# A change to a kernel

A Trainium2 kernel in raw Bass. Each change is traced through the code before it is run; then its result is given, and at the end why.

## The inputs

From the reference program:

~~~python
D_MODEL = 1024
BATCH = 1
SEQ = 256
DEPTH = 2
N_HEADS = 16
HEAD_DIM = D_MODEL // N_HEADS
D_FF = ((8 * D_MODEL // 3 + 127) // 128) * 128
CONV_WIDTH = 3
CHUNK = 64
Q_BLOCK = 128
N_A_LAYERS = DEPTH // 2
N_B_LAYERS = DEPTH - N_A_LAYERS
RMS_EPS = 1e-6
FORGET_BIAS = 3.0
N_MIXERS = 2
N_ATTN_LAYERS = (DEPTH + 1) // 2
N_REC_LAYERS = DEPTH // 2
HEAD_DIM_2 = 64
N_HEADS_2 = D_MODEL // HEAD_DIM_2
N_KV_HEADS = 2
GROUP = N_HEADS_2 // N_KV_HEADS
ATTN_WIDTH = N_HEADS_2 * HEAD_DIM_2
KV_WIDTH = N_KV_HEADS * HEAD_DIM_2
ATTN_IN = 2 * ATTN_WIDTH + 2 * KV_WIDTH
WINDOW = 128
ATTN_BLOCK = 128
ROPE_THETA = 500000.0
ROPE_DIM = HEAD_DIM_2 // 4
REC_HEADS = 8
REC_KEY_DIM = 128
REC_VALUE_DIM = D_MODEL // REC_HEADS
FORGET_DIM = REC_HEADS * REC_KEY_DIM
REC_WIDTH = REC_HEADS * REC_VALUE_DIM
REC_IN = 2 * FORGET_DIM + 2 * REC_WIDTH
REC_CHUNK = 32
NORM_EPS = 1e-6
_drawn_inputs = setup_inputs
def setup_inputs(seed=0):
    out = dict(first_inputs(seed))
    for name, value in second_inputs(seed + 1).items():
        if name != "x":
            out[name + "_2"] = value
    return out
def setup_inputs(seed=0):
    import zlib
    import numpy as np
    out = dict(_drawn_inputs(seed))
    spreads = {}
    factors = {'pre_norm_w_2': 3.141,
     'post_norm_w_2': 4.831,
     'attn_sinks_2': 5.254,
     'rec_lb_logits_2': 2.802,
     'rec_gnorm_w_2': 27.207,
     'attn_b_out_2': 8.0}
    for name, (base, spread) in spreads.items():
        noise = np.random.default_rng([zlib.crc32(name.encode()), seed]).standard_normal(out[name].shape)
        drawn = base * np.exp(spread * noise) if base else spread * noise
        out[name] = __import__('jax').numpy.asarray(drawn.astype(out[name].dtype))
    for name, factor in factors.items():
        out[name] = (out[name] * factor).astype(out[name].dtype)
    return out
~~~

## The kernel

This version passes the check below. Parts that the changes do not touch are left out, as marked.

~~~python
from contextlib import ExitStack
import numpy as np
import concourse.bass as bass
from concourse import mybir
F32 = mybir.dt.float32
F32R = mybir.dt.float32r
BF16 = mybir.dt.bfloat16
I32 = mybir.dt.int32
I8 = mybir.dt.int8
ALU = mybir.AluOpType
ACT = mybir.ActivationFunctionType
AX = mybir.AxisListType
P = 128
D = 1024
T = 256
# ... lines 16 to 21 stand in the diff
KVW = 128
REC_H = 8
EPS = 1e-6
# ... lines 25 to 30 left out
HL = 3
# ... lines 32 to 38 left out
U0, E0 = {}, {}
# ... lines 40 to 42 left out
    U0[_name], E0[_name] = _u, len(V_FREED)
# ... lines 44 to 52 left out
PV = {}
# ... lines 54 to 59 left out
def build(nc, stream, pvec, post_g, x_in, wf, bf, b_in, b_out, sinks, gnorm, pos, out):
    with ExitStack() as ctx:
        def sb(name, shape, dt=F32):
            return ctx.enter_context(nc.sbuf_tensor(name, shape, dt))
        def sem(name):
            return ctx.enter_context(nc.semaphore(name))
# ... lines 66 to 68 left out
        xT_hi = sb("xT_hi", [P, KT, T], F32R)
        xT_lo = sb("xT_lo", [P, KT, T], F32R)
        oT_hi = sb("oT_hi", [P, KT, T], F32R)
        oT_lo = sb("oT_lo", [P, KT, T], F32R)
        h = sb("h", [P, TT, D])
        hn = sb("hn", [P, TT, D])
        qT = sb("qT", [P, KT, T])
        kT = sb("kT", [P, KT, T])
        vt = sb("vt", [P, TT, D])
        gbc = sb("gbc", [P, D])
        pv = sb("pv", [P, NPV])
        arena = sb("arena", [P, 11264])
        ident = sb("ident", [P, P])
# ... lines 82 to 93 stand in the diff
        sink_bc = sb("sink_bc", [P, H])
        gn_bc = sb("gn_bc", [P, P])
        pos_i = sb("pos_i", [P, TT], I32)
        pos_f = sb("pos_f", [P, TT])
# ... lines 98 to 104 stand in the diff
        esink = sb("esink", [P, H, 2])
        rsum = sb("rsum", [P, 2, H, 2])
        lbv = sb("lbv", [P, 5, KT])
        rst = sb("rst", [P, 6, TT * REC_H])
        psC = ctx.enter_context(nc.psum_tensor("psC", [P, 4, 512], F32))
        psD = ctx.enter_context(nc.psum_tensor("psD", [P, 4, 512], F32))
        psD_rows = psD[:, :, :].rearrange("p (t b) n -> p t (b n)", t=TT)
# ... lines 112 to 114 left out
        unit_done = sem("unit_done")
        chunk_freed_v = sem("chunk_freed_v")
        chunk_freed_s = sem("chunk_freed_s")
        x_loaded = [sem(f"x_loaded{i}") for i in range(TT)]
        pv_loaded = sem("pv_loaded")
        small_loaded = sem("small_loaded")
        gbc_loaded = sem("gbc_loaded")
# ... lines 122 to 132 stand in the diff
        scale_spread = sem("scale_spread")
        scale_copied = sem("scale_copied")
        raw_kept = sem("raw_kept")
        rows_done = sem("rows_done")
        xT_turned = sem("xT_turned")
        xT_hi_done = sem("xT_hi_done")
# ... lines 139 to 145 stand in the diff
        rope = {n: sem(f"rope_{n}") for n in ("arg", "sin", "z", "silu", "applied", "q_turned", "q_copied", "k_turned", "k_copied")}
        ffn = [{n: sem(f"ffn{i}_{n}") for n in ("scaled", "centre", "tap1", "gate", "up", "gelu", "g", "g_hi", "g_lo")} for i in range(2)]
        rec = {n: sem(f"rec_{n}") for n in ("v1", "s1", "silu", "ready", "kdiff", "qdiff", "kexp", "qexp", "kx", "qx", "level", "cross", "crossed",
                                            "picked", "o", "osq", "oss", "oguess", "gated", "turned", "ohi", "olo")}
        stored = sem("stored")
        block = ctx.enter_context(nc.Block())
        def region(at, n):
            return arena[:, at:at + n]
        st_abs = [region(384 * i, 384) for i in range(2)]
        st_exp = [region(768 + 384 * i, 384) for i in range(2)]
        st_keep = [region(1536 + 384 * i, 384) for i in range(3)]
# ... lines 157 to 165 stand in the diff
        xs = region(3584, 1024).rearrange("p (g a t) -> p g a t", g=2, a=2)
        qk_tok = region(2304, 2304).rearrange("p (t w) -> p t w", t=TT)
        kdup = region(4608, 512).rearrange("p (t g r d) -> p t g r d", t=TT, g=2, r=2)
        rtmp = region(5120, 1152).rearrange("p (i n d) -> p i n d", i=4, d=ROPE_HALF)
        bin_bc = region(6272, 1280)
        bout_bc = region(7552, 1024)
        ysb = region(8576, 2048).rearrange("p (t n) -> p t n", t=TT)
        gated_t = region(10624, 512).rearrange("p (b n) -> p b n", b=2)
        cum = region(0, 2048)
# ... lines 175 to 179 left out
        hn_T = hn[:, :, :].rearrange("p t (k n) -> p (t k) n", n=T)
# ... lines 181 to 185 left out
        def bank(e, b):
            return psC[:, 2 * (e % 2) + b, :]
        def unit_hi(u):
# ... lines 189 to 194 stand in the diff
            return ap.rearrange("p (b two m) -> p b two m", two=2, m=m)
# ... lines 196 to 200 left out
        def _(sp):
# ... lines 202 to 209 left out
            with sp.Fori(1, whole) as i:
                for s in range(RAW):
# ... lines 212 to 227 stand in the diff
            fills = [(ident_b, 0.0), (neg_tri, -1.0), (neg_ones, -1.0), (mask_stick, 0.0),
                     (mask_causal, 0.0), (mask_window, 0.0)]
            for t, value in fills:
# ... lines 231 to 237 stand in the diff
                nc.gpsimd.memset(half, 1).then_inc(pool_step, 1)
                done += 1
            pool.wait_ge(pool_step, done)
            def keep(view, op, fill, base, pattern, mult):
                return nc.gpsimd.affine_select(out=view, in_=view, compare_op=op, fill=fill, base=base,
                                               pattern=pattern, channel_multiplier=mult)
            keep(ident_b[:, :], ALU.not_equal, 1.0, 0, [[-1, P]], 1).then_inc(consts_pool, 1)
            keep(mask_level[:, 0, :], ALU.not_equal, 1.0, 0, [[-1, P]], 1).then_inc(consts_pool, 1)
            keep(neg_tri[:, :], ALU.is_ge, 0.0, 0, [[-1, P]], 1).then_inc(consts_pool, 1)
            for a in (0, 256):
                keep(mask_stick[:, a:a + P], ALU.is_gt, NEG, 0, [[1, P]], -1).then_inc(consts_pool, 1)
# ... lines 249 to 255 stand in the diff
                done += 1
            pool.wait_ge(pool_step, done)
            for li, m in enumerate(LEVELS[:7]):
# ... lines 259 to 265 stand in the diff
            pool.dma_start(bin_bc, b_in.partition_broadcast(P)).then_inc(bias_loaded, 16)
            pool.dma_start(bout_bc, b_out.partition_broadcast(P)).then_inc(bias_loaded, 16)
# ... lines 268 to 282 left out
        def _(act):
            steps = [0]
            def settle(ins):
                ins.then_inc(act_step, 1)
                steps[0] += 1
                act.wait_ge(act_step, steps[0])
            nsplit = [0]
            def split_hi(u, slot, raw_slot, loads, peeled):
                act.wait_ge(raw_loaded[raw_slot], 16 * loads)
                if not peeled or u >= HL:
                    act.wait_ge(unit_done, u - HL + 1)
                nc.scalar.activation(w_hi[:, slot, :], raw[:, raw_slot, :], ACT.Copy).then_inc(hi_done, 1)
            def split_to(n):
# ... lines 296 to 330 stand in the diff
                chunk_wait(name, c)
                act.wait_ge(row_scale, TT * n + 2)
                nc.scalar.activation(dst, bank(E0[name] + c, 1), ACT.Copy, scale=st[:, 2 * n, 4, 1:2]).then_inc(chunk_freed_s, 1)
# ... lines 334 to 399 left out
            def softmax_attn(w):
                s = sm[w]
                for i in range(H + 5):
# ... lines 403 to 418 left out
                    if i >= 5 and (i - 4) % 2 and (i - 5) // 2 * 2 + 1 < H:
# ... lines 420 to 423 left out
                        else:
                            act.wait_ge(s["out"], 2 * p + 2)
                            src = psC[:, p % 2, 0:T]
# ... lines 427 to 430 left out
            exp_and_ln()
# ... lines 432 to 438 stand in the diff
            split_to(U0["sb_v"] + 2)
# ... lines 440 to 443 left out
            stick()
# ... lines 445 to 456 stand in the diff
            split_to(U0["fox_v"] + 2)
            act.wait_ge(forget["bias"], 1)
            settle(nc.scalar.activation(ftmp[:, 1, :], ftmp[:, 1, :], ACT.Exp, scale=-1.0))
# ... lines 460 to 464 left out
            softmax_attn(0)
# ... lines 466 to 476 stand in the diff
                nc.scalar.activation(zT[:, k, :], zT[:, k, :], ACT.Silu, bias=col("bz", k)).then_inc(rope["silu"], 1)
            exp_and_ln()
            split_to(U0["at_o"] + 3)
            softmax_attn(1)
# ... lines 481 to 486 stand in the diff
            nc.scalar.activation(lbv[:, 1, :], lbv[:, 1, :], ACT.Ln, bias=1.0).then_inc(rec["s1"], 1)
# ... lines 488 to 541 left out
        def _(dve):
            steps = [0]
            def settle(ins):
                ins.then_inc(dve_step, 1)
                steps[0] += 1
                dve.wait_ge(dve_step, steps[0])
# ... lines 548 to 551 left out
            def split_lo(u, slot, raw_slot):
                dve.wait_ge(hi_done, u + 1)
                V.tensor_tensor(w_lo[:, slot, :], raw[:, raw_slot, :], w_hi[:, slot, :].bitcast(F32),
                                ALU.subtract).then_inc(lo_done, 1)
            def split_to(n):
# ... lines 557 to 570 stand in the diff
                    for k in (2 * b, 2 * b + 1):
                        ins = V.scalar_tensor_tensor(xT_lo[:, k, :], psC[:, xbank(n, b), (k % 2) * T:(k % 2) * T + T], col(gain, k),
                                                     xT_hi[:, k, :].bitcast(F32), ALU.mult, ALU.subtract)
# ... lines 574 to 579 stand in the diff
                    dve.wait_ge(ident_made, 1)
# ... lines 581 to 583 left out
            def pre_spread(n):
                dve.wait_ge(scale_spread, n + 1)
                settle(V.tensor_scalar(scale_row[:, :], psD[:, 0, 0:T], -1.0, None, ALU.mult))
            def post(i):
# ... lines 588 to 605 stand in the diff
                chunk_wait(name, c)
                V.tensor_scalar(dst, bank(E0[name] + c, 0), st[:, 2 * n, 4, 0:1], None, ALU.mult).then_inc(chunk_freed_v, 1)
# ... lines 608 to 610 left out
            def evac_features(name, c, dst, scale=None, signal=None, first=0):
                chunk_wait(name, c)
                for b in range(2):
                    k = 4 * (c - first) + 2 * b
                    src, out_ = along(bank(E0[name] + c, b)), dst[:, k:k + 2, :]
# ... lines 616 to 619 left out
                    if signal is not None and b == 0:
                        ins.then_inc(signal, 1)
# ... lines 622 to 628 stand in the diff
                    dve.wait_ge(unit_done, up_done)
                    for g in range(2):
                        V.tensor_tensor(xs[:, g], along(psC[:, 2 * (e % 2) + g, :]), row_bc, ALU.mult).then_inc(f["scaled"], 1)
# ... lines 632 to 680 left out
            def stick():
                s = sz
                for i in range(H + 5):
# ... lines 684 to 688 left out
                    if 0 <= i - 1 < H:
                        j = i - 1
# ... lines 691 to 698 stand in the diff
                        V.tensor_tensor(oT_lo[:, p, :], psC[:, p % 2, 0:T], oT_hi[:, p, :].bitcast(F32),
                                        ALU.subtract).then_inc(s["olo"], 1)
            def softmax_attn(w):
                s = sm[w]
                for i in range(H + 5):
# ... lines 704 to 721 left out
                    if i >= 5 and (i - 4) % 2 and (i - 5) // 2 * 2 + 1 < H:
                        p = (i - 5) // 2
                        src = psC[:, p % 2, 0:T]
                        if w:
                            dve.wait_ge(s["out"], 2 * p + 2)
                            V.tensor_tensor(gated_t[:, p % 2, :], src, zT[:, p, :], ALU.mult).then_inc(s["gated"], 1)
                            src = gated_t[:, p % 2, :]
                        dve.wait_ge(s["ohi"], p + 1)
                        V.tensor_tensor(oT_lo[:, p, :], src, oT_hi[:, p, :].bitcast(F32), ALU.subtract).then_inc(s["olo"], 1)
            V.memset(ones_row[:, :], 1.0)
# ... lines 732 to 741 stand in the diff
                ins = V.tensor_scalar(ang[:, 0, :, d], pos_f[:, :], float(np.float32(inv_freq[d])), None, ALU.mult)
# ... lines 743 to 772 left out
            split_to(U0["ffn0"] + 2)
# ... lines 774 to 779 stand in the diff
            pre(2, "kv")
            split_to(U0["fox_k"] + 2)
# ... lines 782 to 787 left out
            for k in range(KT):
                dve.wait_ge(xT_hi_done, xt_base(2) + 4 + k + 1)
# ... lines 790 to 807 stand in the diff
            split_to(U0["fox_o"] + 3)
# ... lines 809 to 829 left out
                    ins = V.scalar_tensor_tensor(qk_tok[:, tt, 512 * c:512 * c + 512], bank(E0["at_q"] + c, tt),
                                                 st[:, 8, 4, tt:tt + 1], bin_bc[:, 512 * c:512 * c + 512], ALU.mult, ALU.add)
# ... lines 832 to 907 left out
            for g in range(TT * REC_H):
                ins = V.tensor_tensor_scan(cum[:, P * g:P * g + P], ones_row[:, 0:P], X[0][:, P * g:P * g + P], 0.0,
                                           ALU.mult, ALU.add)
            settle(ins)
# ... lines 912 to 918 stand in the diff
                c4, l4 = level_view(cum, m), level_view(LV, m)
                if li >= 1:
# ... lines 921 to 927 stand in the diff
            def query_side(li):
# ... lines 929 to 967 left out
            for tt in range(TT):
# ... lines 969 to 971 left out
                V.tensor_tensor(X[1][:, rows], psD_rows[:, tt, :], hn[:, tt, :], ALU.mult)
                V.tensor_reduce(rst[:, 0, r], X[0][:, rows].rearrange("p (h v) -> p h v", v=P), AX.X, ALU.add).then_inc(rec["oss"], 1)
# ... lines 974 to 983 stand in the diff
                dve.wait_ge(rec["ohi"], b + 1)
                dst = oT_lo[:, 2 * b:2 * b + 2, :].rearrange("p k t -> p (k t)")
# ... lines 986 to 990 left out
        def _(pe):
            MM = nc.tensor.matmul
            def product3(out, lhs, rhs, start, stop):
                MM(out, lhs[0], rhs[0], start=start, stop=False, skip_group_check=True)
                MM(out, lhs[0], rhs[1], start=False, stop=False, skip_group_check=True)
                return MM(out, lhs[1], rhs[0], start=False, stop=stop, skip_group_check=True)
            def turn(n):
# ... lines 998 to 1005 stand in the diff
                pe.wait_ge(diag_made, TT * (n + 1))
# ... lines 1007 to 1009 left out
            def x_wait(n, half):
                pe.wait_ge(xT_lo_done, xt_base(n) + 2 * half + 2)
            def wait_banks(e):
                if e >= 2:
                    pe.wait_ge(chunk_freed_v, V_FREED[e - 2])
                    pe.wait_ge(chunk_freed_s, S_FREED[e - 2])
            def features_half(u, uslot, e, half, xt):
                hi = w_hi[:, uslot, :].rearrange("p (k n) -> p k n", k=4)
                lo = w_lo[:, uslot, :].rearrange("p (k n) -> p k n", k=4)
                pe.wait_ge(lo_done, u + 1)
                for a in range(4):
                    out = psC[:, 2 * (e % 2) + a // 2, (a % 2) * T:(a % 2) * T + T]
                    for k in range(4):
                        kk_ = 4 * half + k
                        ins = product3(out, (hi[:, k, a * P:a * P + P], lo[:, k, a * P:a * P + P]),
                                       (xt[0][:, kk_, :], xt[1][:, kk_, :]), start=(kk_ == 0 and a % 2 == 0),
                                       stop=(kk_ == KT - 1))
                ins.then_inc(unit_done, 1)
            def features(name, n, xt, pre_n=None):
                for c in range(n):
                    e = E0[name] + c
                    wait_banks(e)
                    for half in range(2):
                        u = U0[name] + 2 * c + half
                        if pre_n is not None and c == 0:
                            x_wait(pre_n, half)
                        features_half(u, u % HL, e, half, xt)
                    if pre_n is not None and c == 0:
                        spread_scales(pre_n)
# ... lines 1039 to 1076 left out
            def conv_ffn(layer):
# ... lines 1078 to 1080 left out
                def down(d, u, uslot, par, first, last):
# ... lines 1082 to 1085 left out
                    for tt in range(TT):
                        for c in range(2):
                            for k in range(2):
                                ins = product3(psD[:, 2 * tt + c, :],
# ... lines 1090 to 1097 stand in the diff
                    if j >= 2:
                        pe.wait_ge(f["scaled"], 2 * (j - 1))
# ... lines 1100 to 1121 left out
                u = u0 + 3 * NJ - 1
# ... lines 1123 to 1128 stand in the diff
                    if i < H:
# ... lines 1130 to 1134 left out
                        MM(z[:, 0:T], kT[p0:p0 + DH, k, 0:P], qT[p0:p0 + DH, k, :], start=False, stop=False, skip_group_check=True)
                        MM(z[:, T:384], kT[p0:p0 + DH, k, P:T], qT[p0:p0 + DH, k, P:T], start=False, stop=False,
# ... lines 1137 to 1147 stand in the diff
                        if j % 2 == 0 and j >= 4:
                            pe.wait_ge(s["olo"], j // 2 - 1)
# ... lines 1150 to 1155 left out
            def softmax_attn(w):
                s = sm[w]
                for i in range(H + 4):
                    if i < H:
                        p0, k = DH * (i % 2), i // 2
                        kk_ = i // 8 if w else k
                        if i >= 2:
                            pe.wait_ge(s["exp"], i - 1)
                        z = psD[:, i % 2, :]
# ... lines 1165 to 1172 stand in the diff
                    if 0 <= i - 2 < H:
# ... lines 1174 to 1192 left out
            pe.wait_ge(sz["olo"], H // 2)
            gather("sb_o", ot)
# ... lines 1195 to 1210 stand in the diff
            pe.wait_ge(chunk_freed_v, V_FREED[E0["fox_q"] + 1])
            pe.wait_ge(chunk_freed_s, S_FREED[E0["fox_q"] + 1])
# ... lines 1213 to 1301 left out
            for tt in range(TT):
                pe.wait_ge(rec["gated"], tt + 1)
                for k in range(KT):
                    at = (k % 2) * T + tt * P
                    nc.tensor.transpose(psC[:, k // 2, at:at + P], X[1][:, tt * D + k * P:tt * D + k * P + P],
# ... lines 1307 to 1315 stand in the diff
    n = w.shape[1] // 512
    return np.ascontiguousarray(w.reshape(2, 4, P, n, 512).transpose(3, 0, 2, 1, 4)).reshape(2 * n, P, UNIT)
def ffn_units(up, down):
    cols = np.stack([up[:, :FF].reshape(D, NJ, 256), up[:, FF:].reshape(D, NJ, 256)], axis=2)
# ... lines 1320 to 1362 left out
~~~

## The check

Each version is built for the chip and then run in the instruction-level simulator with its race detector on. The run must end, and the outputs must be finite and agree with the reference within bounds. A version can fail by a data race, a semaphore race, a deadlock, NaN or inf, wrong values, a read of memory that it has not written, or a refusal by the build. The simulator fills memory that was never written with NaN and refuses most reads of bytes that still belong to an earlier tile. The race detector takes semaphore waits and drains, with what follows from them, as order. Queue order serves between TensorE's matmuls and transposes, except in the row-tile case below; on another engine it does not order a compute instruction's write after an earlier compute instruction's read, whatever the distance. It also counts as data races, when nothing orders them, two engines on one PSUM bank and 32-partition quadrant, reads included; two matmuls from different row tiles of one tiling mode into one bank and quadrant; and two Pool instructions in which different Q7 cores both read or both write the same 16 partitions, the cores being counted from each operand's start partition. A wait on an engine's compute instruction covers its earlier compute instructions. Most reads of SBUF or PSUM bytes last written under another tensor's name are refused, padding included.

## Change 1, to the kernel above

~~~diff
--- before.py
+++ after.py
@@ -16,6 +16,7 @@
 TT = T // P
 KT = D // P
 H = 16
+F2 = 48
 DH = D // H
 FF = 2816
 NJ = FF // 256
@@ -82,12 +83,13 @@
         ident_b = sb("ident_b", [P, P], BF16)
         neg_tri = sb("neg_tri", [P, P])
         neg_ones = sb("neg_ones", [P, P])
+        neg_tri_r = sb("neg_tri_r", [P, P], F32R)
+        neg_ones_r = sb("neg_ones_r", [P, P], F32R)
         mask_stick = sb("mask_stick", [P, 384], BF16)
         mask_causal = sb("mask_causal", [P, 384], BF16)
         mask_window = sb("mask_window", [P, 384], BF16)
         mask_level = sb("mask_level", [P, 8, P], I8)
-        wf_sb = sb("wf_sb", [P, KT, H])
-        bf_sb = sb("bf_sb", [H, 1])
+        bf_sb = sb("bf_sb", [F2, 1])
         ones_row = sb("ones_row", [P, T])
         scale_diag = sb("scale_diag", [P, T])
         scale_row = sb("scale_row", [P, T])
@@ -98,7 +100,7 @@
         ang = sb("ang", [P, 4, TT, ROPE_HALF])
         cosin = sb("cosin", [P, 2, TT, ROPE_HALF])
         eps_t = sb("eps_t", [P, 1])
-        st = sb("st", [P, 12, 6, TT])
+        st = sb("st", [P, 12, 9, TT])
         nmx = sb("nmx", [P, 2, H, 2])
         mx = sb("mx", [P, 2, H, 2])
         sums = sb("sums", [P, 2, H, 2])
@@ -122,11 +124,13 @@
         bias_loaded = sem("bias_loaded")
         ident_made = sem("ident_made")
         consts_pool = sem("consts_pool")
+        consts_act = sem("consts_act")
         consts_dve = sem("consts_dve")
         act_step = sem("act_step")
         dve_step = sem("dve_step")
         pool_step = sem("pool_step")
         norm_ss = sem("norm_ss")
+        norm_half = sem("norm_half")
         norm_guess = sem("norm_guess")
         row_scale = sem("row_scale")
         diag_made = sem("diag_made")
@@ -139,7 +143,7 @@
         xT_lo_done = sem("xT_lo_done")
         h_new = sem("h_new")
         ysum = sem("ysum")
-        sz = {n: sem(f"stick_{n}") for n in ("logit", "abs", "exp", "ln", "keep", "later", "prob", "out", "ohi", "olo")}
+        sz = {n: sem(f"stick_{n}") for n in ("logit", "abs", "exp", "ln", "keep", "split", "later", "prob", "out", "ohi", "olo")}
         sm = [{n: sem(f"{s}_{n}") for n in ("logit", "max", "exp", "norm", "turned", "pT", "out", "gated", "ohi", "olo")}
               for s in ("fox", "win")]
         forget = {n: sem(f"forget_{n}") for n in ("product", "bias", "exp", "ln", "cum")}
@@ -157,9 +161,15 @@
         st_prob = [region(2688 + 384 * i, 384) for i in range(3)]
         sm_p = [region(384 * i, 384) for i in range(3)]
         sm_pT = [region(1152 + 384 * i, 384) for i in range(3)]
-        sel = arena[0:H, 5632:7680].rearrange("p (h n) -> p h n", h=H)
-        ftmp = arena[0:H, 8576:9344].rearrange("p (i t) -> p i t", t=T)
-        neg_f = arena[0:H, 9344:9600]
+        flat = [a[:, :, :].rearrange("p k t -> p (k t)") for a in (xT_hi, xT_lo)]
+        st_khi, st_klo = ([a[:, 384 * i:384 * i + 384] for i in range(3)] for a in flat)
+        wf_sb = region(4608, KT * F2).rearrange("p (k n) -> p k n", k=KT)
+        wf_hi, wf_lo = (a[:, 4:6, :].rearrange("p k t -> p (k t)")[:, 0:KT * F2].rearrange("p (k n) -> p k n", k=KT)
+                        for a in (oT_hi, oT_lo))
+        sel = arena[0:F2, 5632:7680].rearrange("p (h n) -> p h n", h=H)
+        ftmp = arena[0:F2, 8576:9344].rearrange("p (i t) -> p i t", t=T)
+        neg_f = flat[1][0:F2, 0:T]
+        sel_r = flat[0][0:F2, :].rearrange("p (h n) -> p h n", h=H)
         cv = region(0, 2048).rearrange("p (b g a t) -> p b g a t", b=2, g=2, a=2)
         ge = region(2048, 1024).rearrange("p (b n) -> p b n", b=2)
         gf = region(3072, 512)
@@ -189,6 +199,13 @@
             return w_hi[:, u % HL, :]
         def unit_lo(u):
             return w_lo[:, u % HL, :]
+        def rows_wait(i, tt, c):
+            if i in (1, 3):
+                done = 2 * tt + c + 1
+                return (rows_done, ROWS0[i] + done) if done < 4 else (unit_done, U0_END[i])
+            if c == 0:
+                return unit_done, U0_END[i] - 2
+            return (rows_done, ROWS0[i] + 1) if tt == 0 else (unit_done, U0_END[i])
         def xbank(n, b):
             return (2 * (E_FIRST[n] % 2) + b) % 4
         def level_view(ap, m):
@@ -212,16 +229,21 @@
                     load(i * RAW + s, s)
             for u in range(whole * RAW, NU):
                 load(u, u % RAW)
-            sp.wait_ge(h_new, 6 * TT)
-            sp.dma_start(out.rearrange("b (t p) d -> p (b t) d", p=P), h[:, :, :]).then_inc(stored, 16)
-            sp.wait_ge(stored, 16)
+            for tt in range(TT):
+                for c in range(2):
+                    sp.wait_ge(h_new, 2 * TT * 5 + 2 * tt + c + 1)
+                    sp.dma_start(out[0, tt * P:tt * P + P, 512 * c:512 * c + 512], h[:, tt, 512 * c:512 * c + 512]).then_inc(stored, 16)
+            sp.wait_ge(stored, 16 * 2 * TT)
         @block.gpsimd
         def _(pool):
             nc.gpsimd.memset(ident[:, :], 0.0).then_inc(pool_step, 1)
             pool.wait_ge(pool_step, 1)
             nc.gpsimd.affine_select(out=ident[:, :], in_=ident[:, :], compare_op=ALU.not_equal, fill=1.0, base=0,
                                     pattern=[[-1, P]], channel_multiplier=1).then_inc(ident_made, 1)
-            for dst, src in ((wf_sb[:, :, :], wf), (bf_sb[:, :], bf), (pos_i[:, :], pos),
+            nc.gpsimd.memset(wf_sb, 0.0).then_inc(pool_step, 1)
+            nc.gpsimd.memset(bf_sb[:, :], 0.0).then_inc(pool_step, 1)
+            pool.wait_ge(pool_step, 3)
+            for dst, src in ((pos_i[:, :], pos), (wf_sb[:, :, 0:H], wf), (wf_sb[:, :, 32:F2], wf), (bf_sb[0:H, :], bf), (bf_sb[32:F2, :], bf),
                              (sink_bc[:, :], sinks.partition_broadcast(P)), (gn_bc[:, :], gnorm.partition_broadcast(P))):
                 pool.dma_start(dst, src).then_inc(small_loaded, 16)
             pool.dma_start(gbc[:, :], post_g[0].partition_broadcast(P)).then_inc(gbc_loaded, 16)
@@ -231,7 +253,7 @@
                 nc.gpsimd.memset(t[:, :], value).then_inc(pool_step, 1)
             nc.gpsimd.memset(sel, 0.0).then_inc(pool_step, 1)
             nc.gpsimd.memset(mask_level[:, :, :], 0).then_inc(pool_step, 1)
-            done = len(fills) + 3
+            done = len(fills) + 5
             pool.wait_ge(pool_step, done)
             for li, m in enumerate(LEVELS[:7]):
                 half = level_view(mask_level[:, li + 1, :], m)[:, :, 1, :]
@@ -249,7 +271,10 @@
                 keep(mask_causal[:, a:a + P], ALU.is_ge, NEG, 0, [[-1, P]], 1).then_inc(consts_pool, 1)
                 keep(mask_window[:, a:a + P], ALU.is_ge, NEG, 0, [[-1, P]], 1).then_inc(consts_pool, 1)
             keep(mask_window[:, P:2 * P], ALU.is_gt, NEG, 0, [[1, P]], -1).then_inc(consts_pool, 1)
-            keep(sel, ALU.not_equal, 1.0, 0, [[-1, H], [0, P]], 1).then_inc(consts_pool, 1)
+            for base in (0, -32):
+                keep(sel, ALU.not_equal, 1.0, base, [[-1, H], [0, P]], 1).then_inc(pool_step, 1)
+                done += 1
+                pool.wait_ge(pool_step, done)
             for li, m in enumerate(LEVELS[:7]):
                 half = level_view(mask_level[:, li + 1, :], m)[:, :, 1, :]
                 keep(half, ALU.is_ge, 0.0, 0, [[-2 * m, P // (2 * m)], [0, m]], 1).then_inc(pool_step, 1)
@@ -259,7 +284,7 @@
                 half = level_view(mask_level[:, li + 1, :], m)[:, :, 1, :]
                 keep(half, ALU.is_ge, 0.0, m - 1, [[2 * m, P // (2 * m)], [0, m]], -1).then_inc(consts_pool, 1)
             def next_gain(i):
-                pool.wait_ge(h_new, TT * i)
+                pool.wait_ge(h_new, 2 * TT * i)
                 pool.dma_start(gbc[:, :], post_g[i].partition_broadcast(P)).then_inc(gbc_loaded, 16)
             for i in range(1, 5):
                 next_gain(i)
@@ -296,35 +321,43 @@
                 for u in range(nsplit[0], min(n, NU)):
                     split_hi(u, u % HL, u % RAW, u // RAW + 1, True)
                 nsplit[0] = max(nsplit[0], min(n, NU))
-            def rows_guess(n, tt, src, junk):
-                nc.scalar.activation(junk, src, ACT.Square, accum_out=st[:, n, 0, tt:tt + 1]).then_inc(norm_ss, 1)
-                act.wait_ge(norm_ss, TT * n + tt + 1)
-                settle(nc.scalar.activation(st[:, n, 1, tt:tt + 1], st[:, n, 0, tt:tt + 1], ACT.Ln,
-                                            bias=eps_t[:, :], scale=1.0 / D))
-                nc.scalar.activation(st[:, n, 2, tt:tt + 1], st[:, n, 1, tt:tt + 1], ACT.Exp, scale=-0.5).then_inc(norm_guess, 1)
-            def junk(tt):
-                return kT[:, 4 * tt:4 * tt + 4, :].rearrange("p k t -> p (k t)")
+            def mean_square(n, tt, c, src, junk):
+                nc.scalar.activation(junk, src, ACT.Square, scale=D ** -0.5,
+                                     accum_out=st[:, n, c, tt:tt + 1]).then_inc(norm_ss, 1)
+                if c:
+                    act.wait_ge(norm_ss, 2 * (TT * n + tt + 1))
+                    act.wait_ge(norm_half, TT * n + tt + 1)
+                    settle(nc.scalar.activation(st[:, n, 5, tt:tt + 1], st[:, n, 1, tt:tt + 1], ACT.Ln, bias=st[:, n, 2, tt:tt + 1]))
+                    nc.scalar.activation(st[:, n, 6, tt:tt + 1], st[:, n, 5, tt:tt + 1], ACT.Exp, scale=-0.5).then_inc(norm_guess, 1)
+            def junk(tt, c):
+                return kT[:, 4 * tt:4 * tt + 4, :].rearrange("p k t -> p (k t)")[:, 512 * c:512 * c + 512]
             def pre(n, gain):
                 for b in range(4):
                     act.wait_ge(xT_turned, KT * TT * n + KT + 2 * b + 2)
                     src = psC[:, xbank(n, b), :]
-                    if n == 2:
-                        nc.scalar.activation(hn_T[:, 2 * b:2 * b + 2, :].rearrange("p k t -> p (k t)"), src, ACT.Copy).then_inc(raw_kept, 1)
                     for k in (2 * b, 2 * b + 1):
                         ins = nc.scalar.activation(xT_hi[:, k, :], src[:, (k % 2) * T:(k % 2) * T + T], ACT.Copy,
                                                    scale=col(gain, k))
                     ins.then_inc(xT_hi_done, 1)
+                    if n == 2 and b == 3:
+                        for kept in range(4):
+                            act.wait_ge(xT_lo_done, xt_base(n) + kept + 1)
+                            nc.scalar.activation(hn_T[:, 2 * kept:2 * kept + 2, :].rearrange("p k t -> p (k t)"),
+                                                 psC[:, xbank(n, kept), :], ACT.Copy).then_inc(raw_kept, 1)
+            def pre_stats(n):
                 for tt in range(TT):
-                    rows_guess(2 * n, tt, h[:, tt, :], junk(tt))
+                    for c in range(2):
+                        mean_square(2 * n, tt, c, h[:, tt, 512 * c:512 * c + 512], junk(tt, c))
             def post(i):
                 for tt in range(TT):
-                    if i == 4:
-                        act.wait_ge(ysum, tt + 1)
-                        src = ysb[:, tt, :]
-                    else:
-                        act.wait_ge(*((unit_done, U0_END[i]) if tt else (rows_done, i + 1)))
-                        src = psD_rows[:, tt, :]
-                    rows_guess(2 * i + 1, tt, src, junk(tt))
+                    for c in range(2):
+                        if i == 4:
+                            act.wait_ge(ysum, 2 * tt + c + 1)
+                            src = ysb[:, tt, 512 * c:512 * c + 512]
+                        else:
+                            act.wait_ge(*rows_wait(i, tt, c))
+                            src = psD[:, 2 * tt + c, :]
+                        mean_square(2 * i + 1, tt, c, src, junk(tt, c))
             def chunk_wait(name, c):
                 act.wait_ge(unit_done, U0[name] + 2 * c + 2)
             def evac(name, c, dst, n):
@@ -432,7 +465,12 @@
             act.wait_ge(pv_loaded, 16)
             act.wait_ge(consts_dve, 1)
             pre(0, "sb_pre")
+            split_to(U0["sb_qk"] + 2)
+            pre_stats(0)
             split_to(4)
+            act.wait_ge(consts_pool, N_CONSTS)
+            nc.scalar.activation(neg_tri_r[:, :], neg_tri[:, :], ACT.Copy).then_inc(consts_act, 1)
+            nc.scalar.activation(neg_ones_r[:, :], neg_ones[:, :], ACT.Copy).then_inc(consts_act, 1)
             act.wait_ge(rope["arg"], 1)
             nc.scalar.activation(cosin[:, :, :, :], ang[:, 2:4, :, :], ACT.Sin).then_inc(rope["sin"], 1)
             exp_and_ln()
@@ -445,12 +483,19 @@
             split_to(U0["ffn0"] + 1)
             post(0)
             pre(1, "ffn_pre0")
+            split_to(U0["ffn0"] + 2)
+            pre_stats(1)
+            act.wait_ge(small_loaded, 16 * 7)
+            nc.scalar.activation(wf_hi, wf_sb, ACT.Copy).then_inc(consts_act, 1)
             conv_ffn(0)
             exp_and_ln()
             split_to(U0["fox_k"] + 1)
             post(1)
             pre(2, "kv")
+            split_to(U0["fox_k"] + 2)
+            pre_stats(2)
             split_to(U0["fox_k"] + 4)
+            act.wait_ge(forget["product"], 1)
             for k in range(KT):
                 act.wait_ge(raw_kept, k // 2 + 1)
                 nc.scalar.activation(oT_hi[:, k, :], hn_T[:, k, :], ACT.Copy, scale=col("fox_pre", k)).then_inc(xT_hi_done, 1)
@@ -466,11 +511,15 @@
             split_to(U0["ffn1"] + 1)
             post(2)
             pre(3, "ffn_pre1")
+            split_to(U0["ffn1"] + 2)
+            pre_stats(3)
             conv_ffn(1)
             exp_and_ln()
             split_to(U0["at_q"] + 1)
             post(3)
             pre(4, "at_pre")
+            split_to(U0["at_q"] + 2)
+            pre_stats(4)
             split_to(U0["at_o"] + 2)
             for k in range(KT):
                 act.wait_ge(rope["z"], k // 2 + 1)
@@ -481,6 +530,8 @@
             split_to(U0["rec_f"] + 1)
             post(4)
             pre(5, "rec_pre")
+            split_to(U0["rec_f"] + 2)
+            pre_stats(5)
             split_to(U0["rec_f"] + 3)
             act.wait_ge(rec["v1"], 1)
             settle(nc.scalar.activation(lbv[:, 1, :], lbv[:, 1, :], ACT.Exp, scale=-1.0))
@@ -557,14 +608,20 @@
                 for u in range(nsplit[0], min(n, NU)):
                     split_lo(u, u % HL, u % RAW)
                 nsplit[0] = max(nsplit[0], min(n, NU))
+            def half_mean(n, tt):
+                at = slice(tt, tt + 1)
+                dve.wait_ge(norm_ss, 2 * (TT * n + tt) + 1)
+                V.tensor_scalar(st[:, n, 2, at], st[:, n, 0, at], EPS, None, ALU.add).then_inc(norm_half, 1)
             def row_scales(n, tt):
-                c = slice(tt, tt + 1)
-                dve.wait_ge(norm_ss, TT * n + tt + 1)
-                settle(V.tensor_scalar(st[:, n, 3, c], st[:, n, 0, c], 1.0 / D, EPS, ALU.mult, ALU.add))
+                at = slice(tt, tt + 1)
+                dve.wait_ge(norm_ss, 2 * (TT * n + tt + 1))
+                dve.wait_ge(norm_half, TT * n + tt + 1)
+                V.tensor_tensor(st[:, n, 3, at], st[:, n, 1, at], st[:, n, 2, at], ALU.add)
                 dve.wait_ge(norm_guess, TT * n + tt + 1)
-                settle(V.scalar_tensor_tensor(st[:, n, 5, c], st[:, n, 2, c], st[:, n, 2, c], st[:, n, 3, c], ALU.mult, ALU.mult))
-                settle(V.tensor_scalar(st[:, n, 5, c], st[:, n, 5, c], -0.5, 1.5, ALU.mult, ALU.add))
-                return V.tensor_tensor(st[:, n, 4, c], st[:, n, 5, c], st[:, n, 2, c], ALU.mult)
+                y = st[:, n, 6, at]
+                settle(V.tensor_scalar(st[:, n, 7, at], y, -0.5, None, ALU.mult))
+                settle(V.scalar_tensor_tensor(st[:, n, 8, at], y, y, st[:, n, 3, at], ALU.mult, ALU.mult))
+                return V.scalar_tensor_tensor(st[:, n, 4, at], st[:, n, 8, at], 3.0, st[:, n, 7, at], ALU.subtract, ALU.mult)
             def pre(n, gain):
                 for b in range(4):
                     dve.wait_ge(xT_hi_done, xt_base(n) + b + 1)
@@ -574,6 +631,7 @@
                     ins.then_inc(xT_lo_done, 1)
             def pre_scales(n):
                 for tt in range(TT):
+                    half_mean(2 * n, tt)
                     row_scales(2 * n, tt).then_inc(row_scale, 1)
                 dve.wait_ge(row_scale, TT * n + 2)
                 if n == 0:
@@ -588,18 +646,24 @@
                 n = 2 * i + 1
                 dve.wait_ge(gbc_loaded, 16 * (i + 1))
                 for tt in range(TT):
-                    if i == 4:
-                        dve.wait_ge(*((unit_done, U0_END[i]) if tt else (rows_done, i + 1)))
-                        V.tensor_tensor(ysb[:, tt, :], psD_rows[:, tt, :], bout_bc, ALU.add).then_inc(ysum, 1)
-                        dve.wait_ge(ysum, tt + 1)
-                        src = ysb[:, tt, :]
-                    else:
-                        dve.wait_ge(norm_ss, TT * n + tt + 1)
-                        src = psD_rows[:, tt, :]
-                    V.tensor_tensor(hn[:, tt, :], src, gbc[:, :], ALU.mult)
+                    for c in range(2):
+                        cols = slice(512 * c, 512 * c + 512)
+                        if i == 4:
+                            dve.wait_ge(*rows_wait(i, tt, c))
+                            V.tensor_tensor(ysb[:, tt, cols], psD[:, 2 * tt + c, :], bout_bc[:, cols], ALU.add).then_inc(ysum, 1)
+                            dve.wait_ge(ysum, 2 * tt + c + 1)
+                            src = ysb[:, tt, cols]
+                        else:
+                            dve.wait_ge(norm_ss, 2 * (TT * n + tt) + c + 1)
+                            src = psD[:, 2 * tt + c, :]
+                        V.tensor_tensor(hn[:, tt, cols], src, gbc[:, cols], ALU.mult)
+                        if c == 0:
+                            half_mean(n, tt)
                     settle(row_scales(n, tt))
-                    V.scalar_tensor_tensor(h[:, tt, :], hn[:, tt, :], st[:, n, 4, tt:tt + 1], h[:, tt, :], ALU.mult,
-                                           ALU.add).then_inc(h_new, 1)
+                    for c in range(2):
+                        cols = slice(512 * c, 512 * c + 512)
+                        V.scalar_tensor_tensor(h[:, tt, cols], hn[:, tt, cols], st[:, n, 4, tt:tt + 1], h[:, tt, cols], ALU.mult,
+                                               ALU.add).then_inc(h_new, 1)
             def chunk_wait(name, c):
                 dve.wait_ge(unit_done, U0[name] + 2 * c + 2)
             def evac(name, c, dst, n):
@@ -622,7 +686,7 @@
                 ins.then_inc(chunk_freed_v, 1)
                 if signal is not None:
                     dve.wait_ge(chunk_freed_v, V_FREED[E0[name] + c])
-                    V.memset(st[:, 0, 5, :], 0.0).then_inc(signal, 1)
+                    V.memset(st[:, 0, 3, :], 0.0).then_inc(signal, 1)
             def conv_ffn(layer):
                 f, u0, e0 = ffn[layer], U0[f"ffn{layer}"], E0[f"ffn{layer}"]
                 def scaled(j, e, up_done):
@@ -691,8 +755,11 @@
                         dve.wait_ge(s["ln"], j + 1)
                         if j >= 3:
                             dve.wait_ge(s["later"], j - 2)
-                        V.scalar_tensor_tensor(st_keep[j % 3], psD[:, j % 4, 0:384], 0.0, st_exp[j % 2], ALU.max,
-                                               ALU.add).then_inc(s["keep"], 1)
+                        kp, hi, lo = (b[j % 3] for b in (st_keep, st_khi, st_klo))
+                        V.scalar_tensor_tensor(kp, psD[:, j % 4, 0:384], 0.0, st_exp[j % 2], ALU.max, ALU.add).then_inc(s["keep"], 1)
+                        dve.wait_ge(s["keep"], j + 1)
+                        settle(V.tensor_copy(hi, kp))
+                        V.tensor_tensor(lo, kp, hi.bitcast(F32), ALU.subtract).then_inc(s["split"], 1)
                     if i >= 5 and (i - 4) % 2 and (i - 5) // 2 * 2 + 1 < H:
                         p = (i - 5) // 2
                         dve.wait_ge(s["ohi"], p + 1)
@@ -732,10 +799,10 @@
             V.memset(eps_t[:, :], EPS).then_inc(consts_dve, 1)
             dve.wait_ge(pv_loaded, 16)
             pre(0, "sb_pre")
-            split_to(1)
+            split_to(2)
             pre_scales(0)
             split_to(3)
-            dve.wait_ge(small_loaded, 16 * 5)
+            dve.wait_ge(small_loaded, 16 * 7)
             settle(V.tensor_copy(pos_f[:, :], pos_i[:, :]))
             inv_freq = np.float32(ROPE_THETA) ** (-(np.arange(ROPE_HALF, dtype=np.float32) * np.float32(2.0) / np.float32(2 * ROPE_HALF)))
             for d in range(ROPE_HALF):
@@ -774,6 +841,8 @@
             pre_scales(1)
             split_to(U0["ffn0"] + 3)
             pre_spread(1)
+            dve.wait_ge(consts_act, 3)
+            V.tensor_tensor(wf_lo, wf_sb, wf_hi.bitcast(F32), ALU.subtract).then_inc(consts_dve, 1)
             conv_ffn(0)
             split_to(U0["fox_k"] + 1)
             post(1)
@@ -790,18 +859,21 @@
                 V.scalar_tensor_tensor(oT_lo[:, k, :], hn_T[:, k, :], col("fox_pre", k), oT_hi[:, k, :].bitcast(F32),
                                        ALU.mult, ALU.subtract).then_inc(xT_lo_done, 1)
             dve.wait_ge(forget["product"], 1)
-            settle(V.tensor_tensor(ftmp[:, 0, :], psD[0:H, 1, 0:T], scale_row[0:H, :], ALU.mult))
+            settle(V.tensor_tensor(ftmp[:, 0, :], psD[0:F2, 1, 0:T], scale_row[0:F2, :], ALU.mult))
             settle(V.tensor_scalar(ftmp[:, 0, :], ftmp[:, 0, :], bf_sb[:, :], None, ALU.add))
             magnitude(ftmp[:, 1, :], ftmp[:, 0, :]).then_inc(forget["bias"], 1)
             split_to(U0["fox_k"] + 6)
             evac_features("fox_k", 1, kT)
             dve.wait_ge(forget["ln"], 1)
             settle(V.scalar_tensor_tensor(ftmp[:, 2, :], ftmp[:, 0, :], 0.0, ftmp[:, 1, :], ALU.min, ALU.subtract))
-            settle(V.tensor_tensor_scan(ftmp[:, 1, :], ones_row[0:H, :], ftmp[:, 2, :], 0.0, ALU.mult, ALU.add))
-            V.tensor_scalar(neg_f[:, :], ftmp[:, 1, :], -1.0, None, ALU.mult).then_inc(forget["cum"], 1)
+            settle(V.tensor_tensor_scan(ftmp[:, 1, :], ones_row[0:F2, :], ftmp[:, 2, :], 0.0, ALU.mult, ALU.add))
             for c in range(2):
                 split_to(U0["fox_v"] + 2 * c + 4)
                 evac("fox_v", c, vt[:, 0, 512 * c:512 * c + 512], 2)
+            dve.wait_ge(consts_pool, N_CONSTS)
+            settle(V.tensor_scalar(neg_f, ftmp[:, 1, :], -1.0, None, ALU.mult))
+            V.scalar_tensor_tensor(neg_f[32:F2], ftmp[32:F2, 1, :], -1.0, neg_f[32:F2].bitcast(F32), ALU.mult, ALU.subtract)
+            V.tensor_copy(sel_r, sel).then_inc(forget["cum"], 1)
             for c in range(2):
                 split_to(U0["fox_q"] + 2 * c + 4)
                 evac_features("fox_q", c, qT, QSCALE)
@@ -912,7 +984,7 @@
             evac_features("rec_q", 1, qT)
             settle(V.memset(sc_diag, 0.0))
             dve.wait_ge(rec["s1"], 4)
-            V.memset(st[:, 0, 5, :], 0.0).then_inc(rec["ready"], 1)
+            V.memset(st[:, 0, 3, :], 0.0).then_inc(rec["ready"], 1)
             q_all = qT[:, :, :].rearrange("p k t -> p (k t)")
             def query_diff(li):
                 m = LEVELS[li]
@@ -921,7 +993,7 @@
                     dve.wait_ge(rec["qx"], li)
                     dve.wait_ge(rec["kx"], li)
                 if m == P:
-                    V.memset(st[:, 0, 5, :], 0.0).then_inc(rec["qdiff"], 1)
+                    V.memset(st[:, 0, 3, :], 0.0).then_inc(rec["qdiff"], 1)
                 else:
                     ref = c4[:, :, 0, m - 1:m].to_broadcast([P, T * REC_H // (2 * m), m])
                     V.tensor_tensor(l4[:, :, 1, :], c4[:, :, 1, :], ref, ALU.subtract).then_inc(rec["qdiff"], 1)
@@ -974,10 +1046,10 @@
                 dve.wait_ge(rec["oss"], tt + 1)
                 settle(V.tensor_scalar(rst[:, 3, r], rst[:, 0, r], 1.0 / P, EPS, ALU.mult, ALU.add))
                 dve.wait_ge(rec["oguess"], tt + 1)
+                V.tensor_scalar(rst[:, 5, r], rst[:, 2, r], -0.5, None, ALU.mult)
                 settle(V.tensor_tensor(rst[:, 4, r], rst[:, 2, r], rst[:, 2, r], ALU.mult))
                 settle(V.tensor_tensor(rst[:, 4, r], rst[:, 4, r], rst[:, 3, r], ALU.mult))
-                settle(V.tensor_scalar(rst[:, 4, r], rst[:, 4, r], -0.5, 1.5, ALU.mult, ALU.add))
-                settle(V.tensor_tensor(rst[:, 5, r], rst[:, 4, r], rst[:, 2, r], ALU.mult))
+                settle(V.scalar_tensor_tensor(rst[:, 5, r], rst[:, 4, r], 3.0, rst[:, 5, r], ALU.subtract, ALU.mult))
                 og = X[1][:, rows].rearrange("p (h v) -> p h v", v=P)
                 V.tensor_tensor(og, og, rst[:, 5, r].unsqueeze(2).to_broadcast([P, REC_H, P]), ALU.mult).then_inc(rec["gated"], 1)
             for b in range(4):
@@ -998,8 +1070,11 @@
                 if n == 0:
                     pe.wait_ge(ident_made, 1)
                 for tt in range(TT):
-                    pe.wait_ge(h_new, TT * (n - 1) + tt + 1) if n else pe.wait_ge(x_loaded[tt], 16)
                     for k in range(KT):
+                        if n == 0 and k == 0:
+                            pe.wait_ge(x_loaded[tt], 16)
+                        if n and k % 4 == 0:
+                            pe.wait_ge(h_new, 2 * (TT * (n - 1) + tt) + k // 4 + 1)
                         at = (k % 2) * T + tt * P
                         nc.tensor.transpose(psC[:, xbank(n, k // 2), at:at + P], h[:, tt, k * P:k * P + P], ident[:, :]).then_inc(xT_turned, 1)
             def spread_scales(n):
@@ -1090,8 +1165,8 @@
                                                (gT_hi[:, par, k, tt * P:tt * P + P], gT_lo[:, par, k, tt * P:tt * P + P]),
                                                (hi[:, k, 512 * c:512 * c + 512], lo[:, k, 512 * c:512 * c + 512]),
                                                start=(first and k == 0), stop=(last and k == 1))
-                        if last and tt == 0:
-                            ins.then_inc(rows_done, 1)
+                            if last and (tt, c) != (1, 1):
+                                ins.then_inc(rows_done, 1)
                     ins.then_inc(unit_done, 1)
                 def chunk(j):
                     e, u = e0 + j, u0 + 3 * j - (1 if j else 0)
@@ -1123,6 +1198,7 @@
                 down(NJ - 1, u, u % HL, (NJ - 1) % 2, False, True)
             def stick():
                 s = sz
+                pe.wait_ge(consts_act, 2)
                 pe.wait_ge(chunk_freed_v, V_FREED[E0["sb_v"] + 1])
                 pe.wait_ge(chunk_freed_s, S_FREED[E0["sb_v"] + 1])
                 for i in range(H + 3):
@@ -1137,11 +1213,13 @@
                            skip_group_check=True).then_inc(s["logit"], 1)
                     if 0 <= i - 2 < H:
                         j = i - 2
-                        pe.wait_ge(s["keep"], j + 1)
-                        z, kp = psD[:, j % 4, :], st_keep[j % 3]
-                        MM(z[:, 0:384], neg_tri[:, :], kp, start=False, stop=False, skip_group_check=True)
-                        MM(z[:, P:T], neg_ones[:, :], kp[:, T:384], start=False, stop=True,
-                           skip_group_check=True).then_inc(s["later"], 1)
+                        pe.wait_ge(s["split"], j + 1)
+                        z = psD[:, j % 4, :]
+                        for part in (st_khi[j % 3], st_klo[j % 3]):
+                            MM(z[:, 0:384], neg_tri_r[:, :], part, start=False, stop=False, skip_group_check=True)
+                            ins = MM(z[:, P:T], neg_ones_r[:, :], part[:, T:384], start=False, stop=(part is not st_khi[j % 3]),
+                                     skip_group_check=True)
+                        ins.then_inc(s["later"], 1)
                     if 0 <= i - 3 < H:
                         j = i - 3
                         pe.wait_ge(s["prob"], j + 1)
@@ -1165,8 +1243,8 @@
                         MM(z[:, 0:384], ident_b[:, :], (mask_window if w else mask_causal)[:, :], start=True, stop=False,
                            skip_group_check=True)
                         if not w:
-                            MM(z[:, 0:P], sel[:, i, :], neg_f[:, 0:P], start=False, stop=False, skip_group_check=True)
-                            MM(z[:, P:384], sel[:, i, :], neg_f[:, :], start=False, stop=False, skip_group_check=True)
+                            MM(z[:, 0:P], sel_r[:, i, :], neg_f[:, 0:P], start=False, stop=False, skip_group_check=True)
+                            MM(z[:, P:384], sel_r[:, i, :], neg_f, start=False, stop=False, skip_group_check=True)
                         MM(z[:, 0:P], qT[p0:p0 + DH, k, 0:P], kT[p0:p0 + DH, kk_, 0:P], start=False, stop=False, skip_group_check=True)
                         MM(z[:, P:384], qT[p0:p0 + DH, k, P:T], kT[p0:p0 + DH, kk_, :], start=False, stop=True,
                            skip_group_check=True).then_inc(s["logit"], 1)
@@ -1195,16 +1273,15 @@
             turn(1)
             conv_ffn(0)
             turn(2)
-            features("fox_k", 1, xt, 2)
-            for k in range(KT):
-                MM(psD[0:H, 1, 0:T], wf_sb[:, k, :], xT_hi[:, k, :].bitcast(F32), start=(k == 0), stop=False, skip_group_check=True)
-                ins = MM(psD[0:H, 1, 0:T], wf_sb[:, k, :], xT_lo[:, k, :].bitcast(F32), start=False, stop=(k == KT - 1),
-                         skip_group_check=True)
+            pe.wait_ge(consts_dve, 2)
+            for half in range(2):
+                x_wait(2, half)
+                for k in range(4 * half, 4 * half + 4):
+                    ins = product3(psD[0:F2, 1, 0:T], (wf_hi[:, k, :], wf_lo[:, k, :]), (xT_hi[:, k, :], xT_lo[:, k, :]),
+                                   start=(k == 0), stop=(k == KT - 1))
             ins.then_inc(forget["product"], 1)
-            wait_banks(E0["fox_k"] + 1)
-            for half in range(2):
-                u = U0["fox_k"] + 2 + half
-                features_half(u, u % HL, E0["fox_k"] + 1, half, xt)
+            pe.wait_ge(raw_kept, 4)
+            features("fox_k", 2, xt, 2)
             tokens("fox_v", 2, xt)
             pe.wait_ge(xT_lo_done, xt_base(3))
             features("fox_q", 2, ot)
@@ -1307,9 +1384,10 @@
                                         ident[:, :]).then_inc(rec["turned"], 1)
             pe.wait_ge(rec["olo"], 4)
             gather("rec_o", ot)
-N_CONSTS = 2 + 1 + 6 + 1 + 1 + 7
+N_CONSTS = 2 + 1 + 6 + 1 + 7
 E_FIRST = [E0[n] for n in ("sb_qk", "ffn0", "fox_k", "ffn1", "at_q", "rec_f")]
 U0_END = [U0["sb_o"] + 4, U0["ffn0"] + 3 * NJ, U0["fox_o"] + 4, U0["ffn1"] + 3 * NJ, U0["at_o"] + 4, U0["rec_o"] + 4]
+ROWS0 = [0, 1, 4, 5, 8, 9]
 def xt_base(n):
     return 4 * n + (8 if n > 2 else 0)
 def column_units(w):
~~~

### Trace

1. Hunks in order.
- `F2 = 48`; new `neg_tri_r`, `neg_ones_r`; `bf_sb` grows to 48 rows; `st` grows to 9 slots.
- New semaphores `consts_act`, `norm_half`, `split`.
- `wf_sb` moves to arena 4608..4992. `wf_hi/lo` alias `oT_hi/lo[:,4:6]`. `st_khi/klo` alias xT flat 0..1152. `sel_r` and `neg_f` alias `xT_hi` and `xT_lo`.
- `rows_wait`; four output DMAs; pool memsets, seven small DMAs, two `keep(sel)`.
- Norm statistics are split by column half; `pre_stats` moves after a split; raw copies move to b==3.
- DVE Newton step, half posts, split keep, forget path.
- PE: per-half `turn`, `rows_done` three times per ffn, F32R stick, F32R forget product, `sel_r` matmuls. Then `N_CONSTS` and `ROWS0`.

2. Pool counts. `pool_step` gets ident 1, wf and bf memsets (3), six fills (9), sel and mask_level (11). `len(fills) + 5` is 11. Each `keep(sel)` increments and is waited on. `consts_pool` loses the sel increment, and `N_CONSTS` drops from 18 to 17. The seven small DMAs match `16 * 7` on ACT and DVE. Any small_loaded wait in omitted lines is not visible.

3. Does `sel` select properly? The first keep fills p==h and the second p-32==h. Rows 16..31 stay 0. There wf and bf are zero, so ftmp is finite and 0 times finite is harmless. Rows 32..47 repeat rows 0..15 and, after the second DVE op, hold `-cum - hi`, the low part. The values are right.

4. Statistics. `scale=D ** -0.5` makes st0 + st1 the mean. Slot 2 is st0+EPS, slot 3 is st1+slot 2, slot 6 is y, slot 7 is -y/2, slot 8 is m·y². The result (slot 8 - 3)(-y/2) is the Newton step. Slot 3 is not settled itself, but the settle on slot 7 is later on the same engine and covers it. The `rst` form is the same algebra.

5. Do ACT and DVE wait in a circle? ACT increments `norm_ss` for c=1 before waiting on `norm_half`; DVE's `half_mean` needs only the c=0 count. At start ACT splits units 0 and 1 before `pre_stats(0)`, and DVE's `split_to(2)` needs just those. For ffn0, unit ffn0+1 waits for unit_done ffn0-1, already met. For fox_k the same holds. The DVE splits before later `pre_scales` are omitted. No circle appears in the printed lines.

6. Rows. A gather adds one, an ffn three: 0, 1, 4, 5, 8, 9, as `ROWS0` says. In `down` the increments follow (0,0), (0,1), (1,0), so `2 * tt + c + 1` is 1, 2, 3; (1,1) takes `U0_END`. For gathers, `column_units` puts both halves of columns 0..511 first, so U0_END-2 frees c=0. DVE reads each bank after ACT's `norm_ss` for it. The gather body is omitted.

7. `h_new` is now 4 per post, 24 in all; the store waits 21..24, `next_gain` 4i, and turn uses `k // 4 + 1`. Does an early `turn` expose hn? For n==2 the hn_T copies run only at b==3, after the last transpose and hence the last `h_new`. Each copy waits `xT_lo_done`, so ACT and DVE do not share the bank. PE waits `raw_kept` 4 before fox_k overwrites psC.

8. Stick. DVE waits `later >= j-2` before rewriting slot j%3, so PE finished part j-3. The hi copy is settled before the subtraction, and `split` covers both. xT's last readers, the sb_v units, precede stick. `neg_tri_r` and `neg_ones_r` are covered by `consts_act` 2. These matmuls all have K=128.

9. wf path. DMA waits pool_step 3, wf_hi waits 112, wf_lo waits `consts_act` 3, PE waits `consts_dve` 2. ACT overwrites `oT_hi[:,4:6]` only after `forget["product"]`, and DVE's writes to `oT_lo[:,4:6]` follow ACT's `xT_hi_done`. The product writes psD[0:48,1] after all post(1) readers.

10. sel_r overwrites xT after both fox_v evacuations, so after PE's reads. PE waits V_FREED of fox_q chunk 1, which DVE increments after the sel_r copy. The data are ordered.

11. PE tiling in `softmax_attn(0)` is the remaining place. Operands: `sel_r[:, i, :]` and `neg_f` occupy partitions 0..47, formerly 0..15. The following line uses `qT[p0:p0 + DH, k, ...]` with `p0 = DH * (i % 2)`, K=64.
- i=0: bank 0; sel at rows 0..47, qT at rows 0..63. Both start at row 0, so one row tile.
- i=1: bank 1; ident_b with K=128, two sel_r matmuls at rows 0..47, then qT and kT at rows 64..127.
- i=15: again bank 1, p0=64.

12. Are those different row tiles of one mode? The TensorE page gives 32-row strips selected by a row mask, and the advanced page names tilings of 64 and 32. K=16 fitted a 32-row tile, another mode than the 64-row qT. K=48 needs two strips, so a 64-row tile at 0, while odd heads use the 64-row tile at 64. M is 128 in both.

13. Does anything separate them? Between the `neg_f` matmul `MM(z[:, P:384], sel_r[:, i, :], ...)` and `MM(z[:, 0:P], qT...)` there is no wait and no other matmul. Both write bank i%2, all quadrants, columns 0..383. The Trainium skill's PSUM page says different row tiles may not access one bank at the same time and leaves the synchronising to software. The only semaphore wait, `s["exp"]`, comes before the group. Queue order does not serve across row tiles by the check.

14. Could the builder place K=48 otherwise? For float32r the PSUM page mentions a forced col_grp, which concerns columns; the Trainium skill does not say that rows are forced to 128. If the builder used a full tile for K=48 the modes would differ and the suspicion would vanish. That is the remaining doubt.

15. Weighing. Counts, aliases, slots and values close. The one fault found is the unordered pair of row tiles at 0 and 64 into psD bank 1 for every odd head of the first softmax attention, which the change makes by widening K from 16 to 48. The forecast is a data race there. If the tile is taken as full height, the version should pass, its riskiest access being `sel_r` in xT, closed by the fox_q `chunk_freed_v` wait.

Verdict before the run: it fails with a data race (chance of passing: 40 in 100).

### Result

The version failed with a data race.

~~~text
PsumBankConflict: PSUM bank conflict (core 0): PE WRITE(psD) and the earlier PE WRITE(psD) both use PSUM bank 5, partitions 0-31, and nothing orders them: the earlier instruction is PE instruction #2603 and engine PE is only synchronized with PE instructions through #2595. PSUM collision: two Tensor Engine matmuls from different row tiles (stationary operands at SBUF partitions 0 and 64, tiling mode 64x128) write the same PSUM bank quadrant (partitions 0-127 and 0-127) without ordering. The PE array runs different row tiles of one tiling mode concurrently; on trn2 this is NRT error 1004 (PSUM_COLLISION) at 4 or more fp32 columns per matmul and silently wrong sums at 1-2 columns.
Prior Instruction I-6400 :  PE Matmult out=[dt.float32@psD_set+640:[[2048, 128], [1, 256]]] in=[dt.float32r@xT_lo_set:[[2048, 48], [1, 256]], dt.float32r@xT_hi_set+128:[[2048, 48], [1, 128]]] start_tensor_calc=False stop_tensor_calc=False tile_size=(64, 128) tile_position=(0, 0) 
Current Instruction I-6401 :  PE Matmult out=[dt.float32@psD_set+512:[[2048, 128], [1, 128]]] in=[dt.float32@kT_set+131072:[[2048, 64], [1, 128]], dt.float32@qT_set+131072:[[2048, 64], [1, 128]]] start_tensor_calc=False stop_tensor_calc=False tile_size=(64, 128) tile_position=(64, 0) 
~~~

## Trying a fix

Step 11 found this fault. #2603 is the K=48 `sel_r` matmul (I-6400), tile (0, 0); I-6401 is the odd head's `qT` matmul, tile (64, 0). Both use mode 64x128 and bank 5, psD's bank 1. Spanning 128 partitions, with `sel_r` zero beyond its selectors, removes the row-tile pair.

~~~diff
--- before.py
+++ after.py
@@ -167,8 +167,9 @@
         wf_hi, wf_lo = (a[:, 4:6, :].rearrange("p k t -> p (k t)")[:, 0:KT * F2].rearrange("p (k n) -> p k n", k=KT)
                         for a in (oT_hi, oT_lo))
-        sel = arena[0:F2, 5632:7680].rearrange("p (h n) -> p h n", h=H)
+        sel = region(5632, 2048).rearrange("p (h n) -> p h n", h=H)
         ftmp = arena[0:F2, 8576:9344].rearrange("p (i t) -> p i t", t=T)
         neg_f = flat[1][0:F2, 0:T]
-        sel_r = flat[0][0:F2, :].rearrange("p (h n) -> p h n", h=H)
+        neg_rows = flat[1][:, 0:T]
+        sel_r = flat[0].rearrange("p (h n) -> p h n", h=H)
         cv = region(0, 2048).rearrange("p (b g a t) -> p b g a t", b=2, g=2, a=2)
         ge = region(2048, 1024).rearrange("p (b n) -> p b n", b=2)
@@ -1244,6 +1245,6 @@
                            skip_group_check=True)
                         if not w:
-                            MM(z[:, 0:P], sel_r[:, i, :], neg_f[:, 0:P], start=False, stop=False, skip_group_check=True)
-                            MM(z[:, P:384], sel_r[:, i, :], neg_f, start=False, stop=False, skip_group_check=True)
+                            MM(z[:, 0:P], sel_r[:, i, :], neg_rows[:, 0:P], start=False, stop=False, skip_group_check=True)
+                            MM(z[:, P:384], sel_r[:, i, :], neg_rows, start=False, stop=False, skip_group_check=True)
                         MM(z[:, 0:P], qT[p0:p0 + DH, k, 0:P], kT[p0:p0 + DH, kk_, 0:P], start=False, stop=False, skip_group_check=True)
                         MM(z[:, P:384], qT[p0:p0 + DH, k, P:T], kT[p0:p0 + DH, kk_, :], start=False, stop=True,
~~~

Both `sel_r` matmuls become full-height, like the `ident_b` one that already precedes `qT` safely in the window attention. Rows 48 to 127 of `sel_r` are copied zeros, and those of `neg_rows` are finite `xT_lo` values, so the sums stay. Counts do not change. `sel` now covers upper partitions of the same arena columns, whose likely users already span all partitions. A later fault hidden by this one is the main risk. Chance of passing: 82 in 100.

The patched version passed the check.

The run confirms that the check passes with both bias matmuls on 128 rows; the patched version was not run on a chip. The patch cures the fault without adding a wait and keeps the F32R bias path with its high and low parts. It gives up only the small height: 80 more rows enter with zero weights. The forecast's "likely users" of the arena columns is a guess at left-out lines, and no run tested a hunk alone.

## Why change 1 failed

The rule is in the check, the message and the PSUM page: different row tiles of one tiling mode may not write one bank and quadrant without order, and queue order does not serve across row tiles. Before the change the bias matmuls had K=16, which by step 12's reading is a 32-row tile and so another mode than the K=64 `qT` matmul.

The fault is real on the chip too: the PSUM page reports error 1004 for such writes at 4 or more fp32 columns; these have 256 and 128.

The trace in hindsight. Steps 11 to 13 decided it, and the message confirms the placement, settling step 14's doubt that a full tile might be used, and step 12's inference of the tile height for K=48.

Step 13 is false in one detail, "columns 0..383": the two instructions it names write columns 128..383 and 0..127, as the offsets 640 and 512 show, and only the bank and quadrants are shared. Step 6 is false for `i == 4` where it says that DVE reads each bank after ACT's `norm_ss`: there DVE reads `psD` after `rows_wait`, and ACT reads only `ysb`. This does no harm.

Steps 2, 5 and 6 rested partly on left-out lines. The pass of the patched version bears out step 14's reasoning that a full-height tile beside the K=64 one raises no conflict. Step 12's account of K=16 as a 32-row tile, hence another mode, was not run here, though it would explain why the earlier kernel passed the check.

To carry over. When a change alters the partition count or the start partition of a matmul whose PSUM bank and quadrant other matmuls also write, work out the row tile of every neighbour: 48 rows at row 0 become a 64-row tile, which can run concurrently with a K=64 matmul at row 64 unless something orders the two.
